# A change to a kernel

A Trainium2 kernel in raw Bass. Each change is traced through the code before it is run; then its result is given, and at the end why.

## The inputs

From the reference program:

~~~python
D_MODEL = 1024
BATCH = 1
SEQ = 128
DEPTH = 2
DEC_BATCH = 1
DEC_SEQ = 128
PAST_LEN = 128
GRID_W = 64
MA_HEADS = 4
MA_DK = 128
MA_DV = 128
MA_CHUNK = 64
NA_HEADS = 8
NA_DH = 64
NA_KR_MAX = 8
NA_KC = 16
NA_QB = 16
NA_KB = NA_QB + NA_KC
CTX_QBLOCK = 128
HG_HEADS = 4
HG_DK = 128
HG_DV = 128
HG_CHUNK = 32
BRANCH_W = 512
MA_W = MA_HEADS * MA_DK
NA_W = NA_HEADS * NA_DH
HG_W = HG_HEADS * HG_DK
N_GROUPS = 4
EXP_PER_GROUP = 4
N_EXPERTS = N_GROUPS * EXP_PER_GROUP
TOP_K_INNER = 2
D_EXPERT = 512
ROPE_BASE = 10000.0
LN_EPS = 1e-5
RMS_EPS = 1e-6
DEEPNORM_ALPHA = (2 * DEPTH) ** 0.25
DEEPNORM_BETA = (8 * DEPTH) ** -0.25
IN_SIZES = (MA_W, MA_W, MA_HEADS * MA_DV, MA_HEADS * MA_DV,
            MA_HEADS, MA_HEADS, MA_HEADS, MA_HEADS,
            NA_W, NA_W, NA_W,
            HG_W, HG_W, HG_W, HG_HEADS * HG_DV, HG_HEADS * HG_DV,
            D_MODEL, D_MODEL, D_MODEL)
N_IN = sum(IN_SIZES)
kernel_name = "hybrid_mlstm_natten_hgrn2_hmoe_diffusion_step"
~~~

The reference program's inputs, by name, type and shape:

~~~text
x_prompt: float32 [1, 128, 1024]
x_sample: float32 [1, 128, 1024]
c: float32 [1, 1024]
cache_na_k: float32 [1, 2, 8, 128, 64]
cache_na_v: float32 [1, 2, 8, 128, 64]
state_mlstm_C: float32 [1, 2, 2, 4, 128, 128]
state_mlstm_n: float32 [1, 2, 2, 4, 128]
state_mlstm_m: float32 [1, 2, 2, 4]
state_hgrn: float32 [1, 2, 2, 4, 128, 128]
c_ctx: float32 [1024]
w_mod: float32 [2, 1024, 6144]
b_mod: float32 [2, 6144]
w_in: float32 [2, 1024, 9232]
b_in: float32 [2, 9232]
mlstm_fbias: float32 [2, 2, 4]
hgrn_lb_logits: float32 [2, 2, 512]
na_rpb: float32 [2, 8, 15, 31]
w_branch: float32 [2, 3, 512, 1024]
w_out: float32 [2, 1024, 1024]
ln_g: float32 [2, 2, 1024]
ln_b: float32 [2, 2, 1024]
w_rg: float32 [2, 1024, 4]
w_re: float32 [2, 1024, 16]
w_e1: float32 [2, 16, 1024, 512]
w_e3: float32 [2, 16, 1024, 512]
w_e2: float32 [2, 16, 512, 1024]
~~~

## The kernel

This version passes the check below. Parts that the changes do not touch are left out, as marked.

~~~python
from contextlib import ExitStack
import numpy as np
import concourse.bass as bass
from concourse import mybir
F32 = mybir.dt.float32
BF16 = mybir.dt.bfloat16
U8 = mybir.dt.uint8
I32 = mybir.dt.int32
ALU = mybir.AluOpType
ACT = mybir.ActivationFunctionType
X = mybir.AxisListType.X
P = 128
D = 1024
DEPTH = 2
G = 2
KT = D // P
W = 512
# ... lines 18 to 20 left out
BT = W // P
NE = 16
FE = 512
# ... lines 24 to 27 left out
ALPHA = (2 * DEPTH) ** 0.25
QSCALE = DK ** -0.5
NSCALE = NAD ** -0.5
RING = 3
SLOT = KT * W
N_MOD, N_IN, N_BR, N_OUT = 12, 18, 3, 2
MOD_SLOT = list(range(N_MOD))
IN_SLOT = [N_MOD + c for c in range(N_IN)]
FIRST_EXPERT_SLOT = N_MOD + N_IN + N_BR + N_OUT
SLOTS = FIRST_EXPERT_SLOT + 3 * NE
CAP = P // 2
PASSES = G * P // CAP
FURTHER = (PASSES - 1) * NE
TURNED_COLS = G * (P + 4)
# ... lines 42 to 68 left out
RING_ORDER = [ring_order(l) for l in range(DEPTH)]
AT = [{item: i for i, item in enumerate(order)} for order in RING_ORDER]
FIRST_EXPERT = [len(order) for order in RING_ORDER]
BASE = [sum(n + 3 * NE for n in FIRST_EXPERT[:l]) for l in range(DEPTH)]
# ... lines 73 to 78 left out
def stream_slot(kind, l, i):
    at = {"mod": MOD_SLOT, "in": IN_SLOT}.get(kind, list(range(N_MOD + N_IN + (N_BR if kind == "out" else 0), SLOTS)))
    return l * SLOTS + at[i]
def fields(sizes):
    at, out = 0, {}
# ... lines 84 to 92 left out
LDATA, N_LDATA = fields([("C0", 2 * W), ("S0", 2 * W), ("rpb", 2 * W), ("ck", W), ("cv", W), ("w_gates", KT * MROWS),
# ... lines 94 to 118 left out
def plan(rounds, first, needs):
    at, q = [], first
# ... lines 121 to 137 left out
READ = {"C11 first": 1, "C11": 2, "C12 first": 3, "C22 first": 4, "C12 second": 5, "C22": 6, "C12": 7}
# ... lines 139 to 147 left out
def build(nc, dram, out):
    ctx = ExitStack()
    with ctx:
# ... lines 151 to 170 left out
        hbuf = sb("hbuf", [P, 13 * W])
# ... lines 172 to 208 left out
        xgT = tbuf[:, 0:2 * W].rearrange("p (k s) -> p k s", k=KT)
        esig = tbuf[:, 2 * W:2 * W + FE // 2]
        ehid = tbuf[:, 2 * W + FE // 2:3 * W]
        ehidT = tbuf[:, 3 * W:3 * W + FE // 2]
        e_sel = tbuf[:, 3 * W + FE // 2:3 * W + FE // 2 + G * P // 2].bitcast(BF16).rearrange("p (g n) -> p g n", g=G)
        e_out = tbuf[:, 4 * W:5 * W]
        turned_slots = [tbuf[:, at:at + TURNED_COLS // 2].bitcast(BF16) for at in (5 * W, 7 * W)]
        turned_last = tbuf[:, 7 * W:7 * W + TURNED_COLS]
        tokens_of = [slice(P + 8, 2 * P + 8), slice(0, P)]
        e_selT = [[t[:, tokens_of[g]] for g in range(G)] for t in turned_slots]
        e_selT_last = [turned_last[:, tokens_of[g]] for g in range(G)]
        even_down = chf[:, 0:SLOT]
        second_down = ldata[:, 0:SLOT]
# ... lines 222 to 229 stand in the diff
        gw_rest = tbuf[:, 6 * W + 224:6 * W + 224 + G * NE].rearrange("p (g n) -> p g n", g=G)
        e_weight = around_ident.rearrange("p (g n) -> p g n", g=G)[:, :, 0:4]
        slot_weight = tbuf[:, 6 * W + 264:6 * W + 265]
        e_pick = tbuf[:, 5 * W + G * P:5 * W + 2 * G * P].rearrange("p (g n) -> p g n", g=G)
        e_pick_b = tbuf[:, 7 * W + G * P:7 * W + G * P + G * P // 2].bitcast(BF16).rearrange("p (g n) -> p g n", g=G)
        h2_parts = hbuf[:, 4 * W:10 * W].bitcast(BF16).rearrange("p (s g n) -> p s g n", s=3, g=G)
        h2_rest = hbuf[:, 10 * W:12 * W]
        rank = tbuf[:, 6 * W:6 * W + G * NE].rearrange("p (g n) -> p g n", g=G)
        sent = tbuf[:, 6 * W + 32:6 * W + 32 + G * NE].rearrange("p (g n) -> p g n", g=G)
# ... lines 239 to 289 left out
        gw = small(G, NE)
        psum = ctx.enter_context(nc.psum_tensor("psum", [P, 8, W], F32))
# ... lines 292 to 294 left out
        FAST_MODS = EX
        PROJ_BANK = {(0, 1): (EX, PP)}
        BR_BANK = [2, 0]
# ... lines 298 to 303 stand in the diff
        def heads(ap):
            return ap.rearrange("p (h n) -> p h n", h=HEADS)
        def crossing(first, second, half, cols):
            base, step = qk[:, first, cols], (second - first) * W + half
            return bass.AP(base.tensor, base.offset, [base.ap[0], [2 * half, base.ap[1][1] // (2 * half)], [step, 2], [1, half]])
        def totals(half):
            if half == 1:
                return f_T
            at = 9 * W + 2 * (W - 2 * W // half)
            return hbuf[:, at:at + 2 * W // half].rearrange("p (d n) -> p d n", d=2)
# ... lines 314 to 329 left out
        ident = c_("ident")
# ... lines 331 to 355 left out
        even_down_loaded = sem("even_down_loaded")
        second_down_loaded, second_up_loaded = sem("second_down_loaded"), sem("second_up_loaded")
        extra_loaded = sem("extra_loaded")
        ahead_loaded = [sem(f"ahead_loaded{i}") for i in range(AHEAD)]
        slot_loaded = [sem(f"slot_loaded{i}") for i in range(RING)]
        first_half_loaded = sem("first_half_loaded")
        next_half_loaded = sem("next_half_loaded")
        bias_loaded = [sem(f"bias_loaded{i}") for i in range(RING)]
        slot_used = sem("slot_used")
# ... lines 365 to 382 left out
        rows_stored = sem("rows_stored")
# ... lines 384 to 424 left out
        xg_ready = sem("xg_ready")
        up_exp = sem("up_exp")
        hid_ready = sem("hid_ready")
        hid_turned = sem("hid_turned")
        hidT_ready = sem("hidT_ready")
        sel_ready = sem("sel_ready")
        sel_turned = sem("sel_turned")
        selT_ready = sem("selT_ready")
        eout_ready = sem("eout_ready")
        slot_weight_read = sem("slot_weight_read")
        out_read = sem("out_read")
        out_high, out_left, out_middle = sem("out_high"), sem("out_left"), sem("out_middle")
        spread = sem("spread")
        dve_chain, pool_chain, act_chain = sem("dve_chain"), sem("pool_chain"), sem("act_chain")
        moe_chain = sem("moe_chain")
# ... lines 440 to 446 left out
        class Chain:
            def __init__(self, eng, s, per, index=0):
                self.eng, self.s, self.per, self.index, self.n = eng, s, per, index, 0
            def __call__(self, ins, alone=None):
# ... lines 451 to 453 left out
                if alone is not None:
                    self.eng.sem_inc(alone, 1)
            def close(self):
                assert self.n <= self.per, (self.s, self.n)
                if self.n < self.per:
                    self.eng.sem_inc(self.s, self.per - self.n)
# ... lines 460 to 482 left out
        def chunk_arrived(eng, l, c):
            i = AT[l]["in", l, c]
            eng.wait_ge(slot_loaded[i % RING], arrived(l, i))
# ... lines 486 to 492 left out
        def added(l, m):
            return MOD_ADDS.index((l, [m])) + 1
        def all_added(l):
# ... lines 496 to 503 stand in the diff
            first_odd = LOADED[l][j] + FIRST_EXPERT[l] // RING + EVEN_IN_RING[j]
            return e * 8 + (first_odd * 16 - 8)
        def first_down_arrived(l):
            return (LOADED[l][2] + FIRST_EXPERT[l] // RING + 1) * 16
        def step(l, e):
            return e + (l * NE + 1)
        def credit(eng, counts):
            for s, per in counts:
                eng.sem_inc(s, per)
        PE_STEP = ((gathered, 1), (sel_turned, 1), (hid_turned, 1), (spread, 4))
        ACT_STEP = ((up_exp, 1), (selT_ready, 1), (hidT_ready, 1), (out_high, 1), (out_middle, 1))
        DVE_STEP = ((pick_ready, 1), (sel_ready, 1), (xg_ready, 1), (hid_ready, 1), (moe_chain, 3),
                    (slot_weight_read, 1), (out_read, 1), (out_left, 1), (eout_ready, 1))
        def fullest_expert(eng, l):
            eng.wait_ge(fullest_ready, l + 1)
            eng.sem_inc(ticks[eng], 1)
            return eng.value_load(fullest[0:1, 0:1], min_val=0, max_val=G * P)
        PE_FURTHER, ACT_FURTHER, DVE_FURTHER = 5, 3, 15
        halves_of = [slice(0, CAP), slice(CAP, P)]
        def further(per, l, p, e, done):
            return p * (NE * per) + (e * per + ((l * FURTHER - NE) * per + 1 + done))
        def further_passes(eng, l, n, one_expert, first, last, skipped, each_pass=lambda p: None):
# ... lines 526 to 532 left out
            with eng.Else():
                for s, n_skipped in skipped:
                    eng.sem_inc(s, n_skipped)
# ... lines 536 to 571 left out
        def _(sp):
            def load(l, i):
                kind, item_l, n = RING_ORDER[l][i]
                j = i % RING
                sp.wait_ge(slot_used, BASE[l] + (i + 1))
                if kind == "none":
                    sp.sem_inc(slot_loaded[j], 16)
                else:
                    sp.dma_start(ring[:, j, :], dram["stream"][stream_slot(kind, item_l, n)]).then_inc(slot_loaded[j], 16)
# ... lines 581 to 585 left out
            def gates(l, sub):
                r = mod_row(GATE[sub], 0, 0)
                sp.wait_ge(rows_stored, l * 16 + 16 + (16 if (l, sub) == (1, 1) else 0))
# ... lines 589 to 598 left out
            def first_chunk(l, i):
                j = i % RING
                source = dram["stream"][stream_slot("in", l, 0)]
                sp.wait_ge(slot_used, BASE[l] + (i + 1))
                sp.dma_start(ring[:, j, 0:SLOT // 2], source[:, 0:SLOT // 2]).then_inc(first_half_loaded, 16)
                if l == 0:
                    sp.wait_ge(slot_used, BASE[l] + (i + 2))
                    sp.dma_start(ring[:, (i + 1) % RING, 0:SLOT // 2], dram["stream"][stream_slot("in", l, 1), :, 0:SLOT // 2]).then_inc(next_half_loaded, 16)
                    load_early(2)
                    load_early(3)
                sp.dma_start(ring[:, j, SLOT // 2:SLOT], source[:, SLOT // 2:SLOT]).then_inc(slot_loaded[j], 16)
            def second_chunk_end(i):
                j = i % RING
                sp.dma_start(ring[:, j, SLOT // 2:SLOT], dram["stream"][stream_slot("in", 0, 1), :, SLOT // 2:SLOT]).then_inc(slot_loaded[j], 16)
# ... lines 613 to 620 left out
            for l in range(DEPTH):
                for i, (kind, _, c) in enumerate(RING_ORDER[l]):
# ... lines 623 to 628 left out
                    if kind == "in":
                        sp.wait_ge(proj_read, l * (2 * N_IN) + (2 * c + 2))
                        if c in BY_FEATURE:
                            sp.dma_start(bias_ring[:, c % RING, 0:HEADS], dram["b_in"][l * N_IN + c, 0].rearrange("(h p) -> p h", p=P), allow_slow_non_contiguous=True)\
# ... lines 633 to 639 stand in the diff
                        layer_data(l)
                        bounds_data()
                    if (kind, c, l) == ("in", 0, 1):
# ... lines 643 to 646 left out
                    if (kind, c) == ("branch", 2):
# ... lines 648 to 657 left out
                        sp.dma_start(second_down, dram["stream"][second + 2]).then_inc(second_down_loaded, 16)
# ... lines 659 to 670 left out
                def expert_slot(e, j, used_at):
                    r = ring_e(l, j)
                    sp.wait_ge(slot_used, used_at)
                    sp.dma_start(ring[:, r, :], dram["stream"][e * 3 + (l * SLOTS + FIRST_EXPERT_SLOT + j)]).then_inc(slot_loaded[r], 16)
                def even_slot(e, j, used_at):
                    sp.wait_ge(slot_used, used_at)
                    sp.dma_start(ahead_slot[j], dram["stream"][e * 3 + (l * SLOTS + FIRST_EXPERT_SLOT + j)]).then_inc(ahead_loaded[j], 16)
                expert_slot(3, 0, used(l, FIRST_EXPERT[l] - 3))
                expert_slot(3, 1, used(l, FIRST_EXPERT[l] - 2))
                expert_slot(0, 2, used(l, FIRST_EXPERT[l] - 1))
                sp.wait_ge(router_mods_filled, l + 1)
                sp.dma_start(extra[0], dram["stream"][second, :, :SLOT // 2]).then_inc(extra_loaded, 16)
                sp.wait_ge(h2_turned, l * 4 + 4)
                sp.dma_start(second_up[2], dram["stream"][second + 1, :, :SLOT // 2]).then_inc(second_up_loaded, 16)
                def even_down_slot(e, used_at):
# ... lines 686 to 711 stand in the diff
                def further_expert(p, e):
                    sp.wait_ge(x_pe, further(PE_FURTHER, l, p, e, 0))
# ... lines 714 to 726 stand in the diff
                sp.wait_ge(x_ready, 4 * DEPTH + g + 1)
                sp.dma_start(out["y"][g], x[:, g, :]).then_inc(y_stored, 16)
            sp.wait_ge(y_stored, 16 * G)
# ... lines 730 to 733 left out
        def _(pe):
            pe.sem_inc(slot_used, RING)
            pe.sem_inc(x_pe, 1)
# ... lines 737 to 739 left out
            def slot(l, *item):
                i = AT[l][item]
                j = i % RING
                pe.wait_ge(slot_loaded[j], arrived(l, i))
# ... lines 744 to 748 left out
            def turn_x(l, sub, g, at):
                pe.wait_ge(x_ready, l * 4 + (2 * sub + g + 1))
                for b in range(2):
                    turn(at + b, x[:, g, b * W:(b + 1) * W]).then_inc(xt_filled, 1)
# ... lines 753 to 770 left out
            def early_columns(part):
                pe.wait_ge(rows_added, part + 1)
# ... lines 773 to 787 left out
            def mod_columns(layers, b):
                for l in layers:
                    for j in range(4):
                        at = 4 * (l - layers[0]) + j
# ... lines 792 to 794 left out
            for l in range(DEPTH):
# ... lines 796 to 920 left out
                def before_first_chunk(q):
                    g, part = q // 2, q % 2
# ... lines 923 to 983 left out
                for q in ([0, 2, 1, 3] if l == 0 else [0, 1, 2, 3]) + list(range(4, QUARTERS)):
                    c, g, part = q // 4, (q // 2) % 2, q % 2
# ... lines 986 to 1033 left out
                for b in range(N_BR):
# ... lines 1035 to 1041 left out
                    for g in range(G):
                        if (b, g) == (0, 1):
                            pe.wait_ge(proj_read, proj(l, N_IN - 1, 1))
                        for hf in range(2):
# ... lines 1046 to 1051 left out
                            mm.then_inc(slot_used if (g, hf) == (1, 1) else br_filled, 1)
# ... lines 1053 to 1057 left out
                def out_proj(g, hf):
# ... lines 1059 to 1062 left out
                    mm.then_inc(slot_used if g else out_filled, 1)
# ... lines 1064 to 1100 left out
                pe.matmul(psum[:, T, 0:NE], rest[1], sent[:, 0, :], start=True, stop=True)
                pe.matmul(psum[:, T, NE:2 * NE], ones, sent[:, 0, :], start=True, stop=False)
                pe.matmul(psum[:, T, NE:2 * NE], rest[1], sent[:, 1, :], start=False, stop=True).then_inc(ranked, 1)
                pe.matmul(psum[:, T + 1, 0:NE], ones, sent[:, 0, :], start=True, stop=False)
                pe.matmul(psum[:, T + 1, 0:NE], ones, sent[:, 1, :], start=False, stop=True).then_inc(totalled, 1)
                if l + 1 == DEPTH:
                    pe.wait_ge(h2_ready, l * 4 + 4)
                    pe.wait_ge(rows_added, len(MOD_ADDS))
                    pe.matmul(psum[0:MROWS, EX + 1, :], fold, rows[:, l, :], start=True, stop=True).then_inc(rows_summed, 1)
                pe.wait_ge(h2_ready, l * 4 + 4)
# ... lines 1111 to 1125 stand in the diff
                    pe.wait_ge(pick_ready, n + 2)
                    pe.wait_ge(xg_ready, n + part if at == XG else n)
                    for j in range(4):
                        for g in range(G):
                            mm = pe.matmul(psum[:, at, j * P:(j + 1) * P], h2tok[:, g, (4 * part + j) * P:(4 * part + j + 1) * P],
                                           e_pick[:, g, :], start=(g == 0), stop=(g == G - 1))
                    mm.then_inc(gathered, 1)
                by_tile = lambda v: [v[:, at:at + FE] for at in range(0, v.shape[-1], FE)]
                w_up_second = by_tile(second_up[2]) + by_tile(second_up[0]) + by_tile(second_up[1])
                w_up_extra = by_tile(extra[0]) + by_tile(extra[1])
                def up(j, e, i, ahead=False, rest=None, first=False, last=False):
                    if first and j:
                        pe.wait_ge(second_up_loaded, (l + 1) * (len(second_up) * 16))
                        w_up = w_up_second
                    elif first or last:
                        pe.wait_ge(extra_loaded, l * 64 + (64 if last else 32))
                        w_up = w_up_extra
                    elif ahead:
                        pe.wait_ge(ahead_loaded[j], e * 8 + (l * (NE // 2 * 16) + 16))
                        w_up = by_tile(ahead_slot[j])
                    else:
                        pe.wait_ge(slot_loaded[ring_e(l, j)], arrived_e(l, e + i, j))
                        w_up = by_tile(ring[:, ring_e(l, j), :])
                    for k in range(KT):
                        if rest is not None and k == KT // 2:
                            pe.wait_ge(xg_ready, rest)
                        for hf in range(2):
                            mm = pe.matmul(psum[halves_of[hf], UP[j], 0:FE // 2], xgT[:, k, halves_of[i]], w_up[k][:, hf * (FE // 2):(hf + 1) * (FE // 2)],
                                           start=(k == 0), stop=(k == KT - 1))
                    mm.then_inc(slot_used, 1)
# ... lines 1156 to 1220 stand in the diff
                    gather(n, 0, XG)
                    pe.wait_ge(rows_added, MOD_ADDS.index((1, ROUTER_MODS[l])) + 1)
                    gather(n, 1, OUT)
                    pe.wait_ge(xg_ready, n + 1)
                    up(0, 0, 0, ahead=True, rest=n + 2)
                    pair(0, first=True)
                    with pe.Fori(2, NE - 3, 2) as e:
                        pair(e)
                    n_fullest = fullest_expert(pe, l)
                    pair(NE - 2, last=True)
# ... lines 1231 to 1235 left out
                pe.sem_inc(x_pe, PE_FURTHER * FURTHER)
# ... lines 1237 to 1289 left out
        def _(act):
            credit(act, ACT_STEP)
            act.sem_inc(x_act, 1)
# ... lines 1293 to 1305 left out
            for l in range(DEPTH):
# ... lines 1307 to 1348 left out
                def t_round(n):
# ... lines 1350 to 1409 left out
                    elif kind == "na_probs":
# ... lines 1411 to 1413 left out
                        act.activation(na_share.rearrange("p (j o n) -> p j o n", j=2, o=2),
                                       n_sum[:, 0, :].rearrange("p (o j) -> p j o", o=2).unsqueeze(3).to_broadcast([P, 2, 2, NAD]), ACT.Copy)                           .then_inc(t_act, 1)
                    else:
                        act.sem_inc(t_act, 1)
                def sum_rows(b):
                    act.wait_ge(rows_summed, l + 1 + (b - EX))
                    link(act.activation(row_sum, psum[0:MROWS, b, :], ACT.Copy), rows_copied)
                    act.dma_start(row_mem[l].rearrange("(r n) -> r n", r=MROWS), row_sum).then_inc(rows_stored, 16)
                def branch_out(b):
                    act.wait_ge(br_turned, l * 2 + (b // 2 + 1))
                    act.activation(brT[:, b // 2, :, :].rearrange("p (b k) t -> p b (k t)", b=2), bank(T, 2), ACT.Copy).then_inc(br_ready, 1)
# ... lines 1425 to 1456 left out
                act.sem_inc(gates_ready, 1)
                act.wait_ge(kv_stored, l * 32 + 32)
                for g in range(G):
                    for b in range(2):
                        act.wait_ge(yt_filled, l * 4 + (2 * g + b + 1))
                        act.activation(hT[:, 4 * b:4 * b + 4, g * P:(g + 1) * P],
                                       bank(4 + 2 * g + b).rearrange("p (k n) -> p k n", k=4), ACT.Copy).then_inc(yt_ready, 1)
# ... lines 1464 to 1473 left out
                def tokens_back(g):
                    for b in range(2):
                        act.wait_ge(h2_turned, l * 4 + (2 * g + b + 1))
                        act.activation(h2tok[:, g, b * W:(b + 1) * W], bank(2 * b + g), ACT.Copy).then_inc(h2_ready, 1)
# ... lines 1478 to 1483 left out
                for i, v in enumerate((r_d, r_e)):
                    act.wait_ge(rt_half, l * 2 + (i + 1))
                    act.activation(v, v, ACT.Exp).then_inc(rt_exp, 1)
# ... lines 1487 to 1520 stand in the diff
                    act.wait_ge(x_ready, l * 4 + 4)
# ... lines 1522 to 1528 stand in the diff
                    n_fullest = fullest_expert(act, l)
                    pair(NE - 2, last=True)
                    return n_fullest
                def further_expert(p, e):
                    act.wait_ge(x_pe, further(PE_FURTHER, l, p, e, 1))
                    act.activation(xgT[:, :, 0:CAP], bank(XG).rearrange("p (k s) -> p k s", k=KT), ACT.Copy)
                    act.activation(turned_last, psum[:, OUT, 0:TURNED_COLS], ACT.Copy).then_inc(x_act, 1)
                    act.wait_ge(x_pe, further(PE_FURTHER, l, p, e, 2))
                    act.activation(esig, psum[:, UP[0], 0:FE // 2], ACT.Exp, scale=-1.0).then_inc(x_act, 1)
                    act.wait_ge(x_pe, further(PE_FURTHER, l, p, e, 3))
                    act.activation(ehidT, psum[:, UP[0], 0:FE // 2], ACT.Copy).then_inc(x_act, 1)
                further_passes(act, l, experts(), further_expert, lambda: None, lambda: None, [(x_act, ACT_FURTHER * FURTHER)])
                act.wait_ge(spread, step(l, NE) * 4)
# ... lines 1542 to 1544 left out
                else:
                    act.wait_ge(layer_mods_filled, 1)
                    act.activation(sig, bank(1), ACT.Copy).then_inc(layer_mods_copied, 1)
# ... lines 1548 to 1552 left out
        def _(dve):
            tt, ts, stt = dve.tensor_tensor, dve.tensor_scalar, dve.scalar_tensor_tensor
            dve.sem_inc(ldata_free, 1)
            dve.sem_inc(x_ready, G)
            dve.sem_inc(proj_read, 2 * RING)
            credit(dve, DVE_STEP)
            dve.sem_inc(x_dve, 1)
# ... lines 1560 to 1565 left out
            ts(mod_scratch, mod_scratch, 1.0, None, ALU.add).then_inc(dve_tick, 1)
# ... lines 1567 to 1570 left out
            for l in range(DEPTH):
# ... lines 1572 to 1594 left out
                if l == 0:
                    dve.wait_ge(b_rows_loaded, DEPTH * 16)
                    for part in range(2):
                        dve.wait_ge(early_filled, part + 1)
# ... lines 1599 to 1652 left out
                def t_round(n):
# ... lines 1654 to 1679 left out
                    elif kind == "decay":
                        for d in range(2):
                            ins = tt(heads(em[:, d, :]), over_heads(mask[1 - d]), heads(bank(T + d)), ALU.subtract)
                            if g == 0:
                                last = (P - 1) * (1 - d)
# ... lines 1685 to 1937 left out
                tt(r_d, lg[:, :, 0:4], r_m1[:, :, 0:1].to_broadcast([P, G, 4]), ALU.subtract).then_inc(rt_half, 1)
# ... lines 1939 to 1945 left out
                def weights():
# ... lines 1947 to 1965 left out
                    dve.sem_inc(ldata_free, 1)
                    dve.wait_ge(totalled, l + 1)
                    link(dve.tensor_reduce(most, psum[:, T + 1, 0:NE], X, ALU.max))
                    ts(fullest[:, :], most, 0.0, None, ALU.add).then_inc(fullest_ready, 1)
# ... lines 1970 to 1973 left out
                def split_tokens(g):
                    dve.wait_ge(h2_high, l + 1)
                    dve.wait_ge(h2_split, l * G + g)
                    tt(h2_rest, h2tok[:, g, :], h2_parts[:, 0, g, :], ALU.subtract).then_inc(h2_left, 1)
                    dve.wait_ge(h2_left, l * G + (g + 1))
                    dve.wait_ge(h2_middle, l * G + (g + 1))
                    tt(h2_parts[:, 2, g, :], h2_rest, h2_parts[:, 1, g, :], ALU.subtract).then_inc(h2_split, 1)
                def pick_pair(n, e, out=e_pick):
                    dve.wait_ge(gathered, n)
                    for i in range(2):
                        for g in range(G):
                            ins = ts(out[:, g, i * CAP:(i + 1) * CAP], c_("iota"), rank[:, g, bass.ds(e + i, 1)], None, ALU.is_equal)
                        ins.then_inc(pick_ready, 1)
                def select(n, e):
                    dve.wait_ge(sel_turned, n)
                    dve.tensor_copy(e_weight, gw_parts[:, :, bass.ds(e, 1), :].rearrange("p g a s -> p g (a s)"))
                    for g in range(G):
# ... lines 1991 to 2047 stand in the diff
                    add_router_mods()
                    tokens_in(n, 0, XG)
                    tokens_in(n + 1, 1, OUT)
                    weights()
                    select(n, 0)
                    silu(n)
                    pair(0, first=True)
                    dve.sem_inc(dve_tick, 1)
                    with dve.Fori(2, NE - 3, 2) as e:
# ... lines 2057 to 2088 left out
                def next_rank(p):
                    ts(rank, rank, -float(CAP), None, ALU.add).then_inc(rank_moved, 1)
                    dve.wait_ge(rank_moved, l * (PASSES - 1) + p)
                    dve.sem_inc(dve_tick, 1)
# ... lines 2093 to 2232 left out
def kernel(**inputs):
# ... lines 2234 to 2247 left out
    for l in range(DEPTH):
# ... lines 2249 to 2262 left out
        def put(name, a):
            at, n = LDATA[name]
# ... lines 2265 to 2305 left out
    dram = {k[3:]: nc.dram_tensor(k, a.shape, mybir.dt.from_np(a.dtype), kind="ExternalInput").ap() for k, a in arrays.items()}
# ... lines 2307 to 2312 left out
~~~

## The check

Each version is built for the chip and then run in the instruction-level simulator with its race detector on. The run must end, and the outputs must be finite and agree with the reference within bounds. A version can fail by a data race, a semaphore race, a deadlock, NaN or inf, wrong values, a read of memory that it has not written, or a refusal by the build. The simulator fills memory that was never written with NaN and refuses most reads of bytes that still belong to an earlier tile.

## Change 1, to the kernel above

~~~diff
--- before.py
+++ after.py
@@ -222,8 +222,7 @@
         second_up = [values[:, :, :, :].rearrange("p g h n -> p (g h n)")[:, 0:2 * W], bias_ring[:, 0:2, :].rearrange("p r n -> p (r n)"),
                      hT[:, :, :].rearrange("p k t -> p (k t)")]
         extra = [hbuf[:, 0:4 * W], spare[:, :, :].rearrange("p a n -> p (a n)")]
-        pass_part = hbuf[:, 12 * W:13 * W]
-        e_parts = hbuf[:, 10 * W:10 * W + 3 * W // 2].bitcast(BF16).rearrange("p (s n) -> p s n", s=3)
+        e_parts = [hbuf[:, at:at + 3 * W // 2].bitcast(BF16).rearrange("p (s n) -> p s n", s=3) for at in (10 * W, 10 * W + 3 * W // 2)]
         around_ident = tbuf[:, 6 * W + 272:6 * W + 272 + TURNED_COLS // 2].bitcast(BF16)
         ident_b = around_ident[:, 4:4 + P]
         gw_parts = tbuf[:, 6 * W + 160:6 * W + 160 + 2 * G * NE].bitcast(BF16).rearrange("p (g n s) -> p g n s", g=G, s=4)
@@ -298,6 +297,8 @@
         Y_MOE = [(2, 3), (6, 7)]
         FURTHER_OUT = [(0, 1), (4, 5)]
         UP, XG, OUT = (0, 1), 4, 5
+        gathered_late = psum[:, 0:2, FE // 2:FE]
+        hid_out = [psum[:, UP[0], FE // 2:FE], psum[:, UP[0], 0:FE // 2]]
         MODS = 5
         def bank(b, n=1):
             return psum[:, b, :] if n == 1 else psum[:, b:b + n, :]
@@ -496,8 +497,9 @@
             return 2 + len(MODS_AFTER[0]) if l == 0 else MOD_ADDS.index((1, ROUTER_MODS[1]))
         def used(l, i):
             return BASE[l] + (RING + i + 1)
-        def used_e(l, e, j):
-            return e * 3 + (BASE[l] + RING + FIRST_EXPERT[l] + j + 1)
+        def used_e(l, e, i, j):
+            at = 0 if isinstance(e, int) and (e, i, j) == (0, 0, 0) else ((-1, 1, 4), (2, 3, 5 if isinstance(e, int) and e == NE - 2 else 6))[i][j]
+            return e * 3 + (BASE[l] + RING + FIRST_EXPERT[l] + at + 1)
         def ring_e(l, j):
             return j
         def arrived_e(l, e, j):
@@ -633,7 +635,7 @@
                               .then_inc(bias_loaded[c % RING], 16)
                         else:
                             if c == 0 and l:
-                                sp.wait_ge(slot_used, used_e(l - 1, NE - 1, 2))
+                                sp.wait_ge(slot_used, used_e(l - 1, NE - 2, 1, 2))
                             sp.dma_start(bias_ring[:, c % RING, :], dram["b_in"][l * N_IN + c]).then_inc(bias_loaded[c % RING], 16)
                     if (kind, c, l) == ("in", 1, 0):
                         sp.dma_start(const[:, CONST_EARLY:], dram["const"][:, CONST_EARLY:CONST_USED]).then_inc(const_loaded, 16)
@@ -686,26 +688,26 @@
                     sp.wait_ge(slot_used, used_at)
                     sp.dma_start(even_down, dram["stream"][e * 3 + (l * SLOTS + FIRST_EXPERT_SLOT + 2)]).then_inc(even_down_loaded, 16)
                 def first_pass():
-                    even_slot(2, 0, used_e(l, 0, 0))
-                    even_slot(2, 1, used_e(l, 0, 1))
-                    expert_slot(3, 2, used_e(l, 0, 2))
+                    even_slot(2, 0, used_e(l, 0, 0, 0))
+                    even_slot(2, 1, used_e(l, 0, 0, 1))
+                    expert_slot(3, 2, used_e(l, 0, 0, 2))
                     sp.wait_ge(h2_split, l * G + G)
-                    even_down_slot(2, used_e(l, 0, 2))
-                    sp.wait_ge(slot_used, used_e(l, 1, 0))
+                    even_down_slot(2, used_e(l, 0, 0, 2))
+                    sp.wait_ge(slot_used, used_e(l, 0, 1, 0))
                     for i, piece in enumerate(extra):
                         sp.dma_start(piece, dram["stream"][l * SLOTS + FIRST_EXPERT_SLOT + 3 * (NE - 1), :, i * (SLOT // 2):(i + 1) * (SLOT // 2)])\
                           .then_inc(extra_loaded, 16)
-                    sp.wait_ge(slot_used, used_e(l, 1, 2))
+                    sp.wait_ge(slot_used, used_e(l, 0, 1, 2))
                     norm(l, 1)
                     gates(l, 1)
                     def next_pair(e, last=False):
-                        even_slot(e + 2, 0, used_e(l, e, 0))
-                        even_slot(e + 2, 1, used_e(l, e, 1))
-                        even_down_slot(e + 2, used_e(l, e, 2))
+                        even_slot(e + 2, 0, used_e(l, e, 0, 0))
+                        even_slot(e + 2, 1, used_e(l, e, 0, 1))
                         if not last:
-                            expert_slot(e + 3, 0, used_e(l, e + 1, 0))
-                        expert_slot(e + 3, 1, used_e(l, e + 1, 1))
-                        expert_slot(e + 3, 2, used_e(l, e + 1, 2))
+                            expert_slot(e + 3, 0, used_e(l, e, 1, 0))
+                        expert_slot(e + 3, 1, used_e(l, e, 1, 1))
+                        even_down_slot(e + 2, used_e(l, e, 0, 2))
+                        expert_slot(e + 3, 2, used_e(l, e, 1, 2))
                     with sp.Fori(2, NE - 5, 2) as e:
                         next_pair(e)
                     next_pair(NE - 4, last=True)
@@ -714,13 +716,13 @@
                     for j in range(3):
                         sp.dma_start(ring[:, j, :], dram["stream"][e * 3 + (l * SLOTS + FIRST_EXPERT_SLOT + j)]).then_inc(x_loaded_slot[j], 16)
                 def first_places():
-                    sp.wait_ge(slot_used, used_e(l, NE - 1, 2))
+                    sp.wait_ge(slot_used, used_e(l, NE - 2, 1, 2))
                 def places_free():
                     sp.wait_ge(x_pe, (l + 1) * FURTHER * PE_FURTHER + 1)
                 first_pass()
                 if l + 1 < DEPTH:
                     for j, m in enumerate(LAYER_MODS):
-                        sp.wait_ge(slot_used, used_e(l, NE - 2, j))
+                        sp.wait_ge(slot_used, used_e(l, NE - 2, 0, j))
                         sp.dma_start(layer_mod_slot[j], dram["stream"][stream_slot("mod", l + 1, m)]).then_inc(layer_mods_loaded[j], 16)
                 further_passes(sp, l, fullest_expert(sp, l), further_expert, first_places, places_free, [(s, 16 * FURTHER) for s in x_loaded_slot])
             for g in range(G):
@@ -1111,15 +1113,16 @@
                 w_down_ring = ring[:, ring_e(l, 2), :].rearrange("p (k n) -> p k n", k=BT)
                 w_down_even = even_down.rearrange("p (k n) -> p k n", k=BT)
                 w_down_second = second_down.rearrange("p (k n) -> p k n", k=BT)
-                def gather_split(n, part, at, first=False):
+                def gather_split(n, part, first=False):
                     pe.wait_ge(pick_ready, n + 2)
-                    pe.wait_ge(xg_ready, n + part if at == XG else n)
+                    pe.wait_ge(xg_ready, n)
                     if first:
                         pe.wait_ge(h2_split, l * G + G)
                     for j in range(4):
                         for g in range(G):
                             for s in range(3):
-                                mm = pe.matmul(psum[:, at, j * P:(j + 1) * P], h2_parts[:, s, g, (4 * part + j) * P:(4 * part + j + 1) * P],
+                                mm = pe.matmul(gathered_late[:, j // 2, j % 2 * P:(j % 2 + 1) * P] if part else psum[:, XG, j * P:(j + 1) * P],
+                                               h2_parts[:, s, g, (4 * part + j) * P:(4 * part + j + 1) * P],
                                                e_pick_b[:, g, :], start=((g, s) == (0, 0)), stop=((g, s) == (G - 1, 2)))
                     mm.then_inc(gathered, 1)
                 def gather(n, part, at):
@@ -1156,65 +1159,76 @@
                 def spread_group(i, g, opens=False):
                     for s in range(3):
                         for hf in range(2):
-                            mm = pe.matmul(bank(Y_MOE[g][hf]), e_selT[i][g][halves_of[hf], :], e_parts[halves_of[hf], s, :], start=opens and s == 0, stop=False)
+                            mm = pe.matmul(bank(Y_MOE[g][hf]), e_selT[i][g][halves_of[hf], :], e_parts[i][halves_of[hf], s, :], start=opens and s == 0, stop=False)
                             if s == 2:
                                 mm.then_inc(spread, 1)
                 def spread_last(g):
                     for hf in range(2):
                         pe.matmul(bank(Y_MOE[g][hf]), e_selT_last[g][halves_of[hf], :], e_out[halves_of[hf], :], start=False, stop=True)\
                           .then_inc(spread, 1)
+                def turn_hidden(n, i):
+                    pe.wait_ge(hid_ready, n + 1)
+                    for j in range(2):
+                        mm = pe.transpose(hid_out[i][:, j * P:(j + 1) * P], ehid[:, j * P:(j + 1) * P], ident)
+                    mm.then_inc(hid_turned, 1)
+                def turn_choice(n):
+                    pe.wait_ge(sel_ready, n + 1)
+                    pe.wait_ge(out_read, n)
+                    for g in (1, 0):
+                        mm = pe.matmul(psum[:, OUT, (1 - g) * (P + 4):(2 - g) * (P + 4)], e_sel[:, g, :], around_ident[:, 4 * g:4 * g + P + 4],
+                                       start=True, stop=True)
+                    mm.then_inc(sel_turned, 1)
+                def spread_rows(n, i, opens=False):
+                    pe.wait_ge(selT_ready, n + 1)
+                    pe.wait_ge(eout_ready, n + 1)
+                    for g in range(G):
+                        spread_group(i, g, opens)
+                def down(n, e, i, first, last):
+                    pe.wait_ge(hidT_ready, n + 1)
+                    pe.wait_ge(selT_ready, n + 1)
+                    from_even = i == 0 and not first
+                    if from_even:
+                        pe.wait_ge(even_down_loaded, e * 8 + l * ((NE // 2 - 1) * 16))
+                    elif i == 0:
+                        pe.wait_ge(slot_loaded[ring_e(l, 2)], first_down_arrived(l))
+                    elif first:
+                        pe.wait_ge(second_down_loaded, l * 16 + 16)
+                    else:
+                        pe.wait_ge(slot_loaded[ring_e(l, 2)], arrived_e(l, e + i, 2))
+                    w_down = w_down_even if from_even else w_down_second if i == 1 and first else w_down_ring
+                    for k in range(BT):
+                        for hf in range(2):
+                            mm = pe.matmul(psum[halves_of[hf], OUT, :], ehidT[:, (k % 2) * P + (k // 2) * CAP:(k % 2) * P + (k // 2) * CAP + CAP],
+                                           w_down[:, k, hf * W:(hf + 1) * W], start=(k == 0), stop=(k == BT - 1))
+                    mm.then_inc(slot_used, 1)
                 def pair(e, first=False, last=False):
-                    for i in range(2):
-                        n = step(l, e + i)
-                        up(1, e, i, ahead=i == 0, first=i == 1 and first)
-                        if i == 1 and not last:
-                            gather_split(n + 1, 0, XG, first=first)
-                        pe.wait_ge(sel_ready, n + 1)
-                        pe.wait_ge(out_read, n)
-                        for g in (1, 0):
-                            mm = pe.matmul(psum[:, OUT, (1 - g) * (P + 4):(2 - g) * (P + 4)], e_sel[:, g, :], around_ident[:, 4 * g:4 * g + P + 4],
-                                           start=True, stop=True)
-                        mm.then_inc(sel_turned, 1)
-                        if not (first and i == 0):
-                            pe.wait_ge(selT_ready, n)
-                            pe.wait_ge(eout_ready, n)
-                            spread_group(1 - i, 0, opens=first)
-                            if i == 1 and not last:
-                                spread_group(1 - i, 1, opens=first)
-                        pe.wait_ge(hid_ready, n + 1)
-                        for j in range(2):
-                            mm = pe.transpose(psum[:, UP[0], j * P:(j + 1) * P], ehid[:, j * P:(j + 1) * P], ident)
-                        mm.then_inc(hid_turned, 1)
-                        if i == 1 and not last:
-                            gather_split(n + 1, 1, XG)
-                        elif not (first and i == 0):
-                            spread_group(1 - i, 1, opens=first)
-                        pe.wait_ge(hidT_ready, n + 1)
-                        pe.wait_ge(selT_ready, n + 1)
-                        from_even = i == 0 and not first
-                        if from_even:
-                            pe.wait_ge(even_down_loaded, e * 8 + l * ((NE // 2 - 1) * 16))
-                        elif i == 0:
-                            pe.wait_ge(slot_loaded[ring_e(l, 2)], first_down_arrived(l))
-                        elif first:
-                            pe.wait_ge(second_down_loaded, l * 16 + 16)
-                        else:
-                            pe.wait_ge(slot_loaded[ring_e(l, 2)], arrived_e(l, e + i, 2))
-                        w_down = w_down_even if from_even else w_down_second if i == 1 and first else w_down_ring
-                        for k in range(BT):
-                            for hf in range(2):
-                                mm = pe.matmul(psum[halves_of[hf], OUT, :], ehidT[:, (k % 2) * P + (k // 2) * CAP:(k % 2) * P + (k // 2) * CAP + CAP],
-                                               w_down[:, k, hf * W:(hf + 1) * W], start=(k == 0), stop=(k == BT - 1))
-                        mm.then_inc(slot_used, 1)
-                        if i == 0:
-                            up(0, e, 1, first=first, last=last)
-                        elif not last:
-                            pe.wait_ge(xg_ready, n + 3)
-                            up(0, e + 2, 0, ahead=True)
-                        else:
-                            pe.wait_ge(out_read, n + 1)
-                            for g in range(G):
-                                spread_last(g)
+                    n = step(l, e)
+                    up(1, e, 0, ahead=True)
+                    pe.wait_ge(moe_chain, n * 3 + 3)
+                    up(0, e, 1, first=first, last=last)
+                    turn_hidden(n, 0)
+                    turn_choice(n)
+                    up(1, e, 1, first=first)
+                    down(n, e, 0, first, last)
+                    if not last:
+                        gather_split(n + 2, 0, first=first)
+                        gather_split(n + 2, 1)
+                    turn_hidden(n + 1, 1)
+                    turn_choice(n + 1)
+                    if not first:
+                        spread_rows(n - 1, 1)
+                    if last:
+                        down(n + 1, e, 1, first, last)
+                        spread_rows(n, 0)
+                        pe.wait_ge(out_read, n + 2)
+                        for g in range(G):
+                            spread_last(g)
+                    else:
+                        spread_rows(n, 0, opens=first)
+                        pe.wait_ge(xg_ready, n + 4)
+                        pe.wait_ge(hidT_ready, n + 2)
+                        up(0, e + 2, 0, ahead=True)
+                        down(n + 1, e, 1, first, last)
                 def experts():
                     n = step(l, 0)
                     pe.wait_ge(out_read, n)
@@ -1487,34 +1501,42 @@
                 def middle(g):
                     act.wait_ge(h2_left, l * G + (g + 1))
                     act.activation(h2_parts[:, 1, g, :], h2_rest, ACT.Copy).then_inc(h2_middle, 1)
-                def sigmoid_exp(n, e):
-                    act.wait_ge(slot_used, used_e(l, e, 0))
+                def sigmoid_exp(n, e, i):
+                    act.wait_ge(slot_used, used_e(l, e, i, 0))
                     act.wait_ge(hid_ready, n)
                     act.activation(esig, psum[:, UP[0], 0:FE // 2], ACT.Exp, scale=-1.0).then_inc(up_exp, 1)
+                def hidden(n, i):
+                    act.wait_ge(hid_turned, n + 1)
+                    act.activation(ehidT, hid_out[i], ACT.Copy).then_inc(hidT_ready, 1)
+                def choice(n, turned, first):
+                    act.wait_ge(sel_turned, n + 1)
+                    if not first:
+                        act.wait_ge(spread, (n - 1) * 4)
+                    act.activation(turned, psum[:, OUT, 0:TURNED_COLS], ACT.Copy).then_inc(selT_ready, 1)
+                def split_rows(n, i):
+                    act.wait_ge(out_read, n + 1)
+                    act.activation(e_parts[i][:, 0, :], e_out, ACT.Copy).then_inc(out_high, 1)
+                    act.wait_ge(out_left, n + 1)
+                    act.activation(e_parts[i][:, 1, :], e_out, ACT.Copy).then_inc(out_middle, 1)
                 def pair(e, first=False, last=False):
-                    for i in range(2):
-                        n = step(l, e + i)
-                        act.wait_ge(sel_turned, n + 1)
-                        if not (first and i == 0):
-                            act.wait_ge(spread, (n - 1) * 4)
-                        turned = turned_last if last and i == 1 else turned_slots[i]
-                        act.activation(turned, psum[:, OUT, 0:TURNED_COLS], ACT.Copy).then_inc(selT_ready, 1)
-                        act.wait_ge(hid_turned, n + 1)
-                        act.activation(ehidT, psum[:, UP[0], 0:FE // 2], ACT.Copy).then_inc(hidT_ready, 1)
-                        split_here = first and i == 0
-                        if split_here:
-                            middle(0)
-                            middle(1)
-                        if last and i == 1:
-                            act.sem_inc(out_high, 1)
-                            act.sem_inc(out_middle, 1)
-                        else:
-                            act.wait_ge(out_read, n + 1)
-                            act.activation(e_parts[:, 0, :], e_out, ACT.Copy).then_inc(out_high, 1)
-                            act.wait_ge(out_left, n + 1)
-                            act.activation(e_parts[:, 1, :], e_out, ACT.Copy).then_inc(out_middle, 1)
-                        if not (last and i == 1):
-                            sigmoid_exp(n + 1, e + i + 1)
+                    n = step(l, e)
+                    sigmoid_exp(n + 1, e, 1)
+                    hidden(n, 0)
+                    choice(n, turned_slots[0], first)
+                    if first:
+                        middle(0)
+                        middle(1)
+                    split_rows(n, 0)
+                    hidden(n + 1, 1)
+                    choice(n + 1, turned_last if last else turned_slots[1], first)
+                    if last:
+                        act.sem_inc(out_high, 1)
+                        act.sem_inc(out_middle, 1)
+                    else:
+                        sigmoid_exp(n + 2, e + 2, 0)
+                        if first and l + 1 == DEPTH:
+                            act.wait_ge(rows_stored, (l + 2) * 16)
+                        split_rows(n + 1, 1)
                 def experts():
                     act.wait_ge(spread, step(l, 0) * 4)
                     act.wait_ge(h2_ready, l * 4 + 4)
@@ -1522,7 +1544,7 @@
                     if l + 1 == DEPTH:
                         sum_rows(EX + 1)
                     act.activation(h2_parts[:, 0, :, :], h2tok, ACT.Copy).then_inc(h2_high, 1)
-                    sigmoid_exp(step(l, 0), 0)
+                    sigmoid_exp(step(l, 0), 0, 0)
                     pair(0, first=True)
                     with act.Fori(2, NE - 3, 2) as e:
                         pair(e)
@@ -1991,57 +2013,67 @@
                         ins = ts(e_sel[:, g, :].rearrange("p (a n) -> p a n", a=2), c_("iota").unsqueeze(1).to_broadcast([P, 2, CAP]),
                                  rank[:, g, bass.ds(e, 1)], None, ALU.is_equal)
                     ins.then_inc(sel_ready, 1)
-                def weighted_rows(n, e, turned, whole=False):
+                def weighted_rows(n, e, i, turned, first=False):
                     dve.wait_ge(selT_ready, n + 1)
                     dve.tensor_reduce(slot_weight, turned[:, P:P + 8], X, ALU.add).then_inc(slot_weight_read, 1)
                     dve.wait_ge(slot_weight_read, n + 1)
-                    dve.wait_ge(slot_used, used_e(l, e, 2))
-                    dve.wait_ge(spread, n * 4)
+                    dve.wait_ge(slot_used, used_e(l, e, i, 2))
+                    if not first:
+                        dve.wait_ge(spread, (n - 1) * 4)
                     ts(e_out, bank(OUT), slot_weight, None, ALU.mult).then_inc(out_read, 1)
-                    if whole:
-                        dve.sem_inc(out_left, 1)
-                        dve.sem_inc(eout_ready, 1)
-                        return
+                def left_of_high(n, i):
                     dve.wait_ge(out_high, n + 1)
-                    tt(e_out, e_out, e_parts[:, 0, :], ALU.subtract).then_inc(out_left, 1)
+                    tt(e_out, e_out, e_parts[i][:, 0, :], ALU.subtract).then_inc(out_left, 1)
+                def left_of_middle(n, i):
                     dve.wait_ge(out_left, n + 1)
                     dve.wait_ge(out_middle, n + 1)
-                    tt(e_parts[:, 2, :], e_out, e_parts[:, 1, :], ALU.subtract).then_inc(eout_ready, 1)
+                    tt(e_parts[i][:, 2, :], e_out, e_parts[i][:, 1, :], ALU.subtract).then_inc(eout_ready, 1)
                 def tokens_in(n, part, at):
                     dve.wait_ge(gathered, n + 1)
-                    dve.tensor_copy(xgT[:, 4 * part:4 * part + 4, :], bank(at).rearrange("p (k s) -> p k s", k=4)).then_inc(xg_ready, 1)
+                    to, by = xgT[:, 4 * part:4 * part + 4, :].rearrange("p (b k) s -> p b k s", b=2), "p (b k s) -> p b k s" if at is not None else "p b (k s) -> p b k s"
+                    source = bank(at).rearrange(by, b=2, k=2) if at is not None else gathered_late.rearrange(by, k=2)
+                    dve.tensor_copy(to, source).then_inc(xg_ready, 1)
                 def silu(n):
                     mlink = Chain(dve, moe_chain, 3, n)
                     dve.wait_ge(up_exp, n + 1)
                     mlink(ts(esig, esig, 1.0, None, ALU.add))
                     mlink(dve.reciprocal(esig, esig))
                     mlink(tt(esig, esig, psum[:, UP[0], 0:FE // 2], ALU.mult))
+                def hidden(n, e, i):
+                    dve.wait_ge(slot_used, used_e(l, e, i, 1))
+                    dve.wait_ge(hid_turned, n)
+                    tt(ehid, esig, psum[:, UP[1], 0:FE // 2], ALU.mult).then_inc(hid_ready, 1)
                 def pair(e, first=False, last=False):
-                    for i in range(2):
-                        n = step(l, e + i)
-                        dve.wait_ge(slot_used, used_e(l, e + i, 1))
-                        dve.wait_ge(hid_turned, n)
-                        tt(ehid, esig, psum[:, UP[1], 0:FE // 2], ALU.mult).then_inc(hid_ready, 1)
-                        if i == 0:
-                            select(n + 1, e + 1)
-                            if not last:
-                                pick_pair(n + 2, e + 2, e_pick_b)
-                            if first:
-                                for g in range(G):
-                                    split_tokens(g)
-                            weighted_rows(n, e, turned_slots[0])
-                            silu(n + 1)
-                        elif not last:
-                            tokens_in(n + 1, 0, XG)
-                            select(n + 1, e + 2)
-                            tokens_in(n + 2, 1, XG)
-                            if first:
-                                for g in range(G):
-                                    link(ts(x[:, g, :], x[:, g, :], ALPHA, None, ALU.mult))
-                            weighted_rows(n, e + 1, turned_slots[1])
-                            silu(n + 1)
-                        else:
-                            weighted_rows(n, e + 1, turned_last, whole=True)
+                    n = step(l, e)
+                    hidden(n, e, 0)
+                    if not last:
+                        pick_pair(n + 2, e + 2, e_pick_b)
+                    if first:
+                        for g in range(G):
+                            split_tokens(g)
+                    silu(n + 1)
+                    select(n + 1, e + 1)
+                    hidden(n + 1, e, 1)
+                    weighted_rows(n, e, 0, turned_slots[0], first)
+                    if not last:
+                        tokens_in(n + 2, 0, XG)
+                    left_of_high(n, 0)
+                    if not last:
+                        tokens_in(n + 3, 1, None)
+                    left_of_middle(n, 0)
+                    if not last:
+                        select(n + 2, e + 2)
+                        if first:
+                            for g in range(G):
+                                link(ts(x[:, g, :], x[:, g, :], ALPHA, None, ALU.mult))
+                        silu(n + 2)
+                        weighted_rows(n + 1, e, 1, turned_slots[1], first)
+                        left_of_high(n + 1, 1)
+                        left_of_middle(n + 1, 1)
+                    else:
+                        weighted_rows(n + 1, e, 1, turned_last)
+                        dve.sem_inc(out_left, 1)
+                        dve.sem_inc(eout_ready, 1)
                 def experts():
                     n = step(l, 0)
                     pick_pair(n, 0, e_pick)
~~~

### Trace

1. The diff, hunk by hunk.
- Views: `pass_part` goes; `e_parts` becomes two buffers, hbuf 10W..11.5W and 11.5W..13W.
- PSUM: `gathered_late` is banks 0 and 1, columns 256..511. `hid_out` is bank 0 columns 256..511 for i=0 and 0..255 for i=1.
- `used_e` gains `i` and a table of positions in `slot_used`.
- SP: arguments and order of the slot waits.
- `gather_split`: part 1 goes to `gathered_late`.
- PE `pair`: split into helpers and reordered, with a new `moe_chain` wait.
- ACT: helpers, a new order and a `rows_stored` wait.
- DVE: helpers, a new order, and the `spread` waits loosened by one step.

2. Does `used_e` match PE's order? Per layer PE increments `slot_used` at up(0,0,0) (0). Pair 0 then gives up(1,0) 1, up(0,·,1) 2, up(1,·,1) 3, down(0) 4, up(0,2,0) 5, down(1) 6. The table gives 0, 1, 4 for i=0 and 2, 3, 6 for i=1. For e=2, (0,0) gives 6-1=5, which agrees. For e=14 no next up exists: 43, 44, 45, 46, 47, and the special 5 gives 42+5=47. That makes 48 = 3*NE increments. The count closes.

3. SP order: first_pass waits 0, 1, 4, 4, 2, 6, then for e=2 it waits 5, 7, 8, 9, 10, 12. Expert 3's up slots are loaded before first_pass, and down(0) at 4 depends on none of these later loads. No cycle is found.

4. Counts with credits, n=1. The initial gathers make `gathered` 3; gather_split(3) waits pick_ready 5 (1+2+2) and xg_ready 3 (1+2). tokens_in(3) waits gathered 4, tokens_in(4) waits 5, and the next up waits xg_ready 5. up(0,e,1) waits moe_chain 6 = credit 3 plus silu(1). A middle pair (e=6, n=7) gives xg_ready 11 and moe_chain 24 by the same sums. These close.

5. Can the engines wait in a circle? PE's down(n) needs hidT and selT n+1, which ACT gives after sigmoid_exp(n+1) at position 2. turn_hidden(n+1) needs silu(n+1) and hidden(n+1), fed by that exp and by up(1,e,1). turn_choice(n+1) needs out_read n+1, whose weighted_rows(n) needs down(n). spread_rows(n) needs left_of_middle(n), which comes after the late tokens_in, whose gather PE already issued. up(0,e+2,0) then feeds sigmoid_exp(n+2). The last pair has no next gather. It closes.

6. SBUF reuse. `e_parts[i]` for step n was last read by spread_rows(n-2); weighted_rows waits `(n - 1) * 4` before out_read, and ACT waits out_read. In pair 0 e_parts overlaps `h2_rest` (10W..12W), but split_tokens, which waits `h2_middle`, precedes weighted_rows on DVE, and ACT's split_rows waits that step's `out_read`. For l=1 the added wait is rows_stored 48, the count that gates(1,1) uses. `turned_slots[i]` is held by the same spread count in choice. `e_out` is rewritten after left_of_middle, behind DVE's own slot_weight_read wait in weighted_rows. `esig` is held by hid_ready n in sigmoid_exp(n), and `ehidT` by hid_turned after the previous down. These byte ranges close.

7. PSUM bytes: may PE overwrite unread columns? hid_out[0] is freed for the late gather by `pe.wait_ge(hidT_ready, n + 1)` in down. up(0,e,1) waits for silu(n). turn_hidden(n+1,1) follows hid_ready n+2, hence silu(n+1). up(0,e+2,0) waits hidT_ready n+2 and xg_ready n+4. The accumulation groups in one bank and quadrant run one after another on PE, so a `start` clears bits of finished groups only. Byte for byte nothing collides.

8. PSUM by bank: is every pair of engines on bank 0 kept apart? In pair 0 (n=1), PE issues up(0,0,1) into bank 0, then `turn_hidden(n, 0)` waits hid_ready 2 and writes bank 0 columns 256..511. ACT issues `sigmoid_exp(n + 1, e, 1)`, which waits slot_used position 2 and hid_ready 2, and reads `psum[:, UP[0], 0:FE // 2]`, bank 0, all 128 partitions. Both are released by the same two events: the end of up(0,0,1) and DVE's hidden(1). No wait stands between the transposes and the exp. The Trainium skill's PSUM page states that a TensorE write and a ScalarE read of one bank and quadrant at once raise a collision even at disjoint columns.

9. Is that the only place? DVE's silu(n+1) reads bank 0 columns 0..255 while ACT's hidden(n,0) reads 256..511; hidden needs hid_turned n+1 and silu needs up_exp n+2, with no order between them except ACT's issue order. PE's gather_split part 1 writes bank 1 columns 256..511 while DVE's hidden(n+1) reads bank 1 columns 0..255: the first waits pick_ready n+4, the second slot_used position 3, and nothing orders the pair. turn_hidden(n+1,1) writes bank 0 while the late tokens_in reads banks 0 and 1. The removed code transposed into bank 0 only after its readers were done and gathered into XG only, so these sharings are new.

10. Semaphore increments in the last pair. ACT's out_middle activation for step n is followed by hidden(n+1), choice(n+1), then `act.sem_inc(out_middle, 1)`. The waits between are hid_turned n+2, sel_turned n+2 and spread n*4, and the last covers spread_rows(n-1). None needs out_middle n+1. The skill says that a sequencer increment does not wait for dispatched engine work, so left_of_middle(n)'s wait for n+1 could also be met by that plain increment. Formerly PE's wait for eout_ready n before the hidden transposes ordered it. DVE's closing increments are covered by the slot_weight_read wait. This is a second, weaker suspicion, first reached at expert 15 of layer 0.

11. Operands: the late tokens_in reads a 4-D view [P,2,2,128] by one VectorE copy, legal by shape. ACT and DVE have PSUM access, and DVE takes one PSUM input per op. Uses of `pass_part` or the old `e_parts` in left-out lines cannot be judged.

12. Weighing: values, counts and byte ranges hold, so finite wrong values or a hang are unlikely. The bank 0 overlap of step 8 arises in the first pair and depends on no unlikely timing; the doubtful increment of step 10 comes much later. The forecast is a PSUM bank conflict between PE's transposes and ACT's exponential. A pass remains possible if the detector judges PSUM by bytes, where every shared column is ordered.

Verdict before the run: it fails with a data race (chance of passing: 36 in 100).

### Result

The version failed with a data race.

~~~text
PsumBankConflict: PSUM bank conflict (core 0): Activation READ(psum) and the earlier PE WRITE(psum) both use PSUM bank 0, partitions 0-31, and nothing orders them: the earlier instruction is PE instruction #1127 and engine Activation is only synchronized with PE instructions through #1125.
Prior Instruction I-2247 :  PE Matmult out=[dt.float32@psum_set+384:[[4096, 128], [1, 128]]] in=[dt.float32@const_set:[[1477, 128], [1, 128]], dt.float32@tbuf_set+1408:[[4096, 128], [1, 128]]] start_tensor_calc=True stop_tensor_calc=True is_transpose=True tile_size=(128, 128) tile_position=(0, 0)  update:S[hid_turned]++1
Current Instruction I-5393 : ACT Activation wait:S[hid_ready]>=2 out=[dt.float32@tbuf_set+1024:[[4096, 128], [1, 256]]] in=[dt.float32@psum_set:[[4096, 128], [1, 256]], 0, -1, 0] func=ActivationFunctionType.Exp  update:S[up_exp]++1
~~~

## Trying a fix

Step 8: PE #1127 is `turn_hidden(n, 0)`; ACT's exponential, waiting `hid_ready` 2, knows PE only through #1125. Both touch bank 0. The repair must order them, plus step 9's bank pairs and step 10's increment; ACT taking `hidden` first also settles its pairing with `silu`.

~~~diff
--- before.py
+++ after.py
@@ -1213,5 +1213,7 @@
                     if not last:
                         gather_split(n + 2, 0, first=first)
+                        pe.wait_ge(hid_ready, n + 2)
                         gather_split(n + 2, 1)
+                        pe.wait_ge(xg_ready, n + 4)
                     turn_hidden(n + 1, 1)
                     turn_choice(n + 1)
@@ -1521,6 +1523,6 @@
                 def pair(e, first=False, last=False):
                     n = step(l, e)
+                    hidden(n, 0)
                     sigmoid_exp(n + 1, e, 1)
-                    hidden(n, 0)
                     choice(n, turned_slots[0], first)
                     if first:
@@ -1531,4 +1533,5 @@
                     choice(n + 1, turned_last if last else turned_slots[1], first)
                     if last:
+                        act.wait_ge(out_middle, n + 1)
                         act.sem_inc(out_high, 1)
                         act.sem_inc(out_middle, 1)
~~~

ACT now waits `hid_turned` before the exponential, and `up_exp` puts both ACT reads before `silu`. `hid_ready` n+2 frees banks 0 and 1 for the late gather; `xg_ready` n+4 ends its read before the next transposes. Each wait is fed by work PE has already issued, so no circle appears. The counts are unchanged. What remains is a hidden fault in the new SBUF sharing or in left-out lines. Chance of passing: 75 in 100.

The patched version passed the check.

The run confirms that the four changes (three added waits and one moved call) together close the message's pair and leave nothing that the check reports; nothing was run on a chip. The patch cures the fault by real waits. It gives up the exponential beside the first transposes. `pe.wait_ge(xg_ready, n + 4)` also holds `turn_choice(n + 1)` and `spread_rows(n - 1, 1)`, which touch neither shared bank. No run tested the gather waits or the `out_middle` wait alone.

## Why change 1 failed

The rule that decides is on the Trainium skill's PSUM page: a TensorE write and a ScalarE read in one bank and quadrant collide even at disjoint columns. An overlap would therefore harm a chip with an error and wrong data (not run). The original kernel also transposed into bank 0, but PE issued the `up(0, e, 1` that the next exponential waits for after the transposes, so they had finished.

The trace in hindsight. The forecast before the run was right, and step 8 decided it with the very pair of the message.

One slip, in step 10: "PE's wait for eout_ready n before the hidden transposes". The removed line used the second step's n, so in step 10's numbering the value is n + 1.

Step 9's further sharings keep their columns in the patched version, but a wait now stands between each pair. `hid_ready` n+2 puts the late gather after DVE's reads of banks 0 and 1, `xg_ready` n+4 puts the second transposes after the late `tokens_in`, and `up_exp` puts `silu` after ACT's copy.

Step 10's doubt is closed there by `act.wait_ge(out_middle, n + 1)`: the plain increment is now ordered after the increment that DVE's wait counts. Whether the check would have reported its absence is not run. The first result settles step 12's doubt: between two engines the checker judges PSUM by bank and partitions, not by bytes. Step 11 left unprinted uses of the views open, and the passing run found no fault in them.

To carry over. When a change parks a second value in the unused columns of a PSUM bank, list every engine's access to that bank and find an order, made by waits, between any two accesses by different engines that share a 32-partition quadrant of it, because disjoint columns do not separate two engines.
